# Conditioned trunk block with S5, SSD and gating mixers plus feed-forward

A Trainium2 kernel in Tile, and a series of changes to it. Each change is traced through the code, then its result is given.

The kernel normalises the tokens in three tiles, keeps each as a high and a low float32r part in `hi` and `lo`, and projects them with three matmuls per contraction block in `mm3`. Python generators (`adaln`, `s5_prep_all`, `right`, `outputs`) let the code interleave the modulation matmuls, the S5 preparation and the two SSD directions on the five engines. Intermediate results pass through DRAM tiles such as `z_d`, `y_d` and `m5_d`; `mixed_tile` gathers them, `out_slab` adds the gated projection into `acc`, and a second norm and a feed-forward stage follow. Every tag of a pool has a fixed number of slots, a tile takes its slot at its first write, and the slot passes on when all accessors of the earlier tile are done. The scheduler derives semaphore waits from the recorded reads and writes of the tiles.

## The kernel

This version passes the check below. Parts that the changes do not touch are left out, as marked.

~~~python
import math
from contextlib import ExitStack, contextmanager
import numpy as np
import concourse.bass as bass
import concourse.tile as tile
from concourse import mybir
from concourse._compat import with_exitstack
F32 = mybir.dt.float32
F32R = mybir.dt.float32r
ACT = mybir.ActivationFunctionType
ALU = mybir.AluOpType
PSUM = bass.MemoryType.PSUM
DRAM = bass.MemoryType.DRAM
D = 1024
KD = 8
NCTX = 256
NLAT = 1024
NT = NCTX + NLAT
TILES = [(0, 256), (256, 512), (768, 512)]
STREAM = [0, 1, 1]
DFF = 4096
EPS = 1e-6
XW = 1284
JP = 163
NCH = 10
TWO_PI = 2.0 * math.pi
PI_HI = 6.28125
PI_MID = 1.9350051879882812e-03
PI_LO = TWO_PI - PI_HI - PI_MID
MAGIC = 12582912.0
def xoff(c):
    return c * 128 + (4 if c >= 2 else 0)
@with_exitstack
def trunk_kernel(ctx: ExitStack, tc: tile.TileContext, I, O):
    nc = tc.nc
    V, S, G, T = nc.vector, nc.scalar, nc.gpsimd, nc.tensor
    def load(dst, src, eng=None):
        (eng or nc.sync).dma_start(out=dst, in_=src)
    def f32(ap):
        return ap.bitcast(F32)
    def tt(out, a, b, op, eng=V):
        eng.tensor_tensor(out=out, in0=a, in1=b, op=op)
    def stt(out, a, sc, b, op0, op1):
        V.scalar_tensor_tensor(out=out, in0=a, scalar=sc, in1=b, op0=op0, op1=op1)
    def act(out, in_, func, **kw):
        S.activation(out=out, in_=in_, func=func, **kw)
    def split(hi, lo, src):
        act(hi, src, ACT.Copy)
        tt(lo, src, f32(hi), ALU.subtract)
    def cmul(ore, oim, are, aim, bre, bim, t1, t2, eng):
        tt(t1, are, bre, ALU.mult, eng)
        tt(t2, aim, bim, ALU.mult, eng)
        tt(ore, t1, t2, ALU.subtract, eng)
        tt(t1, are, bim, ALU.mult, eng)
        tt(t2, aim, bre, ALU.mult, eng)
        tt(oim, t1, t2, ALU.add, eng)
    cst = ctx.enter_context(tc.tile_pool(name="cst", bufs=1))
    dram = ctx.enter_context(tc.tile_pool(name="dram", bufs=1, space=DRAM))
    big = ctx.enter_context(tc.tile_pool(name="big", bufs=1))
    wp = ctx.enter_context(tc.tile_pool(name="wp", bufs=2))
    u_d = dram.tile([256, NT], F32, name="u_d")
    mix_d = dram.tile([256, NT], F32, name="mix_d")
    z_d = dram.tile([512, NT], F32, name="z_d")
    y_d = dram.tile([512, NT], F32, name="y_d")
    xbc_d = dram.tile([2, 4, 128, XW], F32, name="xbc_d")
    m5_d = dram.tile([256, NT], F32, name="m5_d")
    u5_d = dram.tile([16, 8, 16, JP], F32, name="u5_d")
    y5_d = dram.tile([16, 8, 16, 161], F32, name="y5_d")
    kt_d = dram.tile([16, 8, 16, 128], F32, name="kt_d")
    yc_d = dram.tile([8, 128, 576], F32, name="yc_d")
    xt_d = dram.tile([8, 128, 512], F32, name="xt_d")
    et_d = dram.tile([8, 128, 784], F32, name="et_d")
    rows_d = dram.tile([2, 80, 128], F32, name="rows_d")
    pk1 = cst.tile([128, PK1_N], F32, name="pk1")
    load(pk1, I["pk1"])
    pk2 = cst.tile([128, PK2_N], F32, name="pk2")
    def field(name, pk3=None):
        t, tab = (pk1, PK1) if name in PK1 else (pk2, PK2) if name in PK2 else (pk3, PK3)
        o, shape = tab[name]
        n = int(np.prod(shape))
        v = t[:, o:o + n]
        if len(shape) == 2:
            v = v.rearrange("p (a b) -> p a b", a=shape[0])
        return v
# ... lines 85 to 88 left out
    ones = cst.tile([128, 128], F32, name="ones")
    G.memset(ones, 1.0)
    epst = cst.tile([128, 1], F32, name="epst")
    G.memset(epst, EPS)
    mod = cst.tile([128, 48, 2], F32, name="mod")
    gs1 = cst.tile([128, 8, 2], F32, name="gs1")
    gs2 = cst.tile([128, 8, 2], F32, name="gs2")
    cwh = cst.tile([128, 8, 5], F32, name="cwh")
    cbh = cst.tile([128, 8], F32, name="cbh")
    glubh = cst.tile([128, 2], F32, name="glubh")
    nega = cst.tile([128, 16], F32, name="nega")
    ps = ctx.enter_context(tc.tile_pool(name="ps", bufs=1, space=PSUM))
    psw = [None]
    @contextmanager
    def banks(name):
        with tc.tile_pool(name=name, bufs=1, space=PSUM) as psw[0]:
            yield
    psA = ExitStack()
    psA.enter_context(banks("psA"))
    def bank(tag, bufs=1):
        return (psw[0] if tag[0] == "w" else ps).tile([128, 512], F32, tag=tag, name=f"ps_{tag}", bufs=bufs)
    sc = cst.tile([128, 8, 32], F32, name="sc")
    V.memset(sc, 0.0)
    th = cst.tile([128, 8, 2], F32, name="thc")
# ... lines 113 to 117 left out
    def big_tiles(t):
        n = TILES[t][1]
        hi[t] = big.tile([128, KD, n], F32R, tag=f"hi{t}", name=f"hi{t}")
        lo[t] = big.tile([128, KD, n], F32R, tag=f"lo{t}", name=f"lo{t}")
    def adaln(q, wtile, W=1024):
        n = W // 4
        J = n // 128
        pa = bank("ad")[:, 0:n]
        for k in range(8):
            w = wtile()
            load(w, I["ada_w"][k * 128:(k + 1) * 128, q * W:(q + 1) * W])
            for i in range(4):
                T.matmul(pa[32 * i:32 * i + 32, :], lhsT=sc[:, k, :],
                         rhs=w[:, i * n:(i + 1) * n], start=(k == 0), stop=(k == 7))
            if k < 7:
                yield
        rw = cst.tile([128, 256], F32, tag="adar", name="adar", bufs=1)[:, 0:n]
        S.copy(rw, pa)
        pt = bank("ad")[:, 0:n]
        for j in range(J):
            T.transpose(pt[:, j * 128:(j + 1) * 128], rw[:, j * 128:(j + 1) * 128], ident)
        cs = slice(q * 4 * J, (q + 1) * 4 * J)
        tt(mod[:, cs, :].rearrange("p (i j) s -> p i j s", i=4),
           pt.rearrange("p (j i z) -> p i j z", j=J, i=4)[:, :, :, 0:2],
           adab[:, cs].rearrange("p (i j) -> p i j", i=4).unsqueeze(3).to_broadcast([128, 4, J, 2]),
           ALU.add)
        yield
    def rstd(pss_ap, r_ap, n):
        act(r_ap, pss_ap, ACT.Sqrt, scale=1.0 / n, bias=epst)
        V.reciprocal(out=r_ap, in_=r_ap)
    def rows_rstd(sq, n, d, tag="ad", bufs=1):
        nb = n // 128
        rt = cst.tile([128, 4], F32, tag="rt", name="rt", bufs=3)[:, 0:nb]
        p = bank(tag, bufs)
        for j in range(nb):
            for i, q in enumerate(sq):
                T.matmul(p[:, j:j + 1], lhsT=q[:, j * 128:(j + 1) * 128], rhs=ones[:, 0:1],
                         start=(i == 0), stop=(i == len(sq) - 1))
        rstd(p[:, 0:nb], rt, d)
        p = bank(tag, bufs)
        for j in range(nb):
            T.matmul(p[:, j * 128:(j + 1) * 128], lhsT=rt[:, j:j + 1].to_broadcast([128, 128]), rhs=ident,
                     start=True, stop=True)
        return p[:, 0:n]
    def wslab(src, eng=None):
        raw = wp.tile([128, 8, 128], F32, tag="wraw", name="wraw", bufs=2)
        load(raw, src.rearrange("(k p) m -> p k m", p=128), eng)
        wh = wp.tile([128, 8, 128], F32R, tag="wh", name="wh", bufs=2)
        wl = wp.tile([128, 8, 128], F32R, tag="wl", name="wl", bufs=2)
        split(wh, wl, raw)
        return wh, wl
    def mm3(out, wh, wl, xh, xl, nk):
        for k in range(nk):
            T.matmul(out, lhsT=wh(k), rhs=xh(k), start=(k == 0), stop=False)
            T.matmul(out, lhsT=wh(k), rhs=xl(k), start=False, stop=False)
            T.matmul(out, lhsT=wl(k), rhs=xh(k), start=False, stop=(k == nk - 1))
    def proj_tile(t, w):
        p = bank("mm", 2)
        n = TILES[t][1]
        mm3(p[:, :n], lambda k: w[0][:, k, :], lambda k: w[1][:, k, :],
            lambda k: hi[t][:, k, :], lambda k: lo[t][:, k, :], KD)
        return p[:, :n]
    evp = ctx.enter_context(tc.tile_pool(name="evp", bufs=1))
    pcv = ctx.enter_context(tc.tile_pool(name="pcv", bufs=1))
    p1 = ctx.enter_context(tc.tile_pool(name="p1", bufs=1))
    def xbt(name, shape, dt=F32):
        return p1.tile(shape, dt, tag="xb", name=name, bufs=2)
    def cvt(name, shape, dt=F32):
        return pcv.tile(shape, dt, tag="cv", name=name, bufs=2)
    def ev(name, dt=F32):
        return evp.tile([128, 512], dt, tag="ev", name=name, bufs=7)
    BLK = [(t, o) for t in range(3) for o in range(0, TILES[t][1], 256)]
    xb_ = []
    def x_block(i, px):
        t, o = BLK[i]
        if i == 2:
            x = big.tile([128, KD, 256], F32, tag="hi2", name="x2")
        else:
            x = px.tile([128, KD, 256], F32, tag="x", name="x", bufs=2)
        c0 = TILES[t][0] + o
        load(x, I["xT"].rearrange("(k p) n -> p k n", p=128)[:, :, c0:c0 + 256])
        xb_.append(x)
    def x_stats(i):
        t, o = BLK[i]
        sq = []
        for j in range(4):
            sq.append(ev("sq").rearrange("p (a n) -> p a n", a=2))
            act(sq[j], xb_[i][:, 2 * j:2 * j + 2], ACT.Square)
        r = ev("r")[:, 0:256]
        S.copy(r, rows_rstd([q[:, a] for q in sq for a in range(2)], 256, D))
        return r
    def x_norm(i, r):
        t, o = BLK[i]
        if o == 0:
            big_tiles(t)
        s = STREAM[t]
        for k in range(KD):
            h, l = hi[t][:, k, o:o + 256], lo[t][:, k, o:o + 256]
            x = xb_[i][:, k]
            stt(x, x, gs1[:, k, s:s + 1], r, ALU.mult, ALU.mult)
            act(h, x, ACT.Identity, bias=mod[:, k, s:s + 1])
            stt(l, x, mod[:, k, s:s + 1], f32(h), ALU.add, ALU.subtract)
    def ada_norm1():
        stage = []
        for tag in ("hi2", "lo2", "hi1", "lo1"):
            st_ = big.tile([128, 4, 1024], F32, tag=tag, name="adaw")
            stage += [st_[:, i, :] for i in range(4)]
        for q in (1, 0):
            for _ in adaln(q, lambda: stage.pop(0)):
                pass
        stt(gs1, mod[:, 8:16, :], 1.0, g1.unsqueeze(2).to_broadcast([128, 8, 2]), ALU.add, ALU.mult)
    s5h0, s5dd = field("h0"), field("s5dd")
    s5rho = cst.tile([128, 16], F32, name="s5rho")
    s5fin = cst.tile([128, 2, 2, 8], F32, name="s5fin")
    def s5_tables(pool, tmp):
        def tl(name, shape=(128, 16)):
            return tmp.tile(list(shape), F32, name=name)
        R = {}
        c = pool.tile([128, 2, 8, 16], F32, name="s5c")
        bb = pool.tile([128, 2, 2, 8, 16], F32, name="bb")
        pwy = pool.tile([128, 2, 8, 2, 9], F32, name="pwy")
        pwx = pool.tile([128, 2, 8, 2, 8], F32, name="pwx")
        el = pool.tile([128, 2, 16, 17], F32, name="el")
        eh = pool.tile([128, 2, 16, 9], F32, name="eh")
        pk3 = tmp.tile([128, PK3_N], F32, name="pk3")
        load(pk3, I["pk3"])
        lre, lim, st = field("lamre", pk3), field("lamim", pk3), tl("step")
        b = field("b5", pk3).rearrange("p r (g c) -> p r g c", g=8)
        c0 = field("c5", pk3).rearrange("p r (g c) -> p r g c", g=8)
# ... lines 247 to 257 left out
        for cc in (PI_HI, PI_MID, PI_LO):
            stt(xi, k, -cc, xi, ALU.mult, ALU.add)
        PI_F = float(np.nextafter(np.float32(math.pi), np.float32(0)))
        V.tensor_scalar(out=xi, in0=xi, scalar1=-PI_F, scalar2=PI_F, op0=ALU.max, op1=ALU.min)
# ... lines 262 to 266 left out
        ph = tmp.tile([128, 2, 16], F32, name="ph")
        act(ph[:, 0], xc, ACT.Sin)
        act(ph[:, 1], xi, ACT.Sin)
        lb = tmp.tile([128, 2, 16], F32, name="lb")
# ... lines 271 to 280 left out
        cf = tmp.tile([128, 2, 16], F32, name="cf")
# ... lines 282 to 289 left out
        ta = tmp.tile([128, 2, 8, 16], F32, name="ta_")
        tb = tmp.tile([128, 2, 8, 16], F32, name="tb_")
# ... lines 292 to 296 left out
        pw = tmp.tile([128, 2, 16, 9], F32, name="pw")
# ... lines 298 to 301 left out
        tp1 = tmp.tile([128, 16, 8], F32, name="tp1")
        tp2 = tmp.tile([128, 16, 8], F32, name="tp2")
# ... lines 304 to 316 left out
        gp1 = tmp.tile([128, 16, 8], F32, name="gp1")
        gp2 = tmp.tile([128, 16, 8], F32, name="gp2")
        u = [ph, tmp.tile([128, 2, 16], F32, name="pha"), tmp.tile([128, 2, 16], F32, name="phb")]
# ... lines 320 to 339 left out
    def s5_prep(pool, R, gp, pk, bds):
        E = G
        c, bb, pwy, pwx = R["c"], R["bb"], R["pwy"], R["pwx"]
        Y = pool.tile([128, 2, 2, 9, 16], F32, tag="Y", name="Y", bufs=1)
        A = pool.tile([128, 2, 18, 16], F32, tag="pA", name="pA", bufs=1)
        B = pool.tile([128, 2, 18, 16], F32, tag="pB", name="pB", bufs=1)
# ... lines 346 to 352 left out
        yz = pool.tile([128, 2, 288], F32, tag="yz", name="yz", bufs=1)
# ... lines 354 to 358 left out
        AB = wp.tile([128, 8, 128], F32, tag="wraw", name="AB", bufs=2).rearrange("p a b -> p (a b)")
        A2, B2 = [AB[:, i * 512:(i + 1) * 512].rearrange("p (r d k c) -> p r d k c", r=2, d=2, k=8) for i in range(2)]
        for d in range(2):
            Bb = bb[:, :, d, gp].unsqueeze(2).to_broadcast([128, 2, 8, 16])
            for i, t_ in enumerate((A2, B2)):
                P = pwx[:, i, gp, d].unsqueeze(1).unsqueeze(3).to_broadcast([128, 2, 8, 16])
# ... lines 365 to 368 left out
        X = A2
# ... lines 370 to 374 left out
        xT_ = pool.tile([128, 512], F32, tag="xT_", name="xT_", bufs=1)
# ... lines 376 to 388 left out
        Et = pool.tile([128, 2, 2, 196], F32, tag="Et", name="Et", bufs=1)
        ea = pool.tile([128, 2, 8, 16], F32, tag="pA", name="ea", bufs=1)
        eb = pool.tile([128, 2, 8, 16], F32, tag="pB", name="eb", bufs=1)
        dg = lambda z, i: z[:, i].rearrange("p (d g) k -> p d g k", d=2)[:, :, gp]
        L = [dg(el, i)[:, :, 0:16].unsqueeze(2).to_broadcast([128, 2, 8, 16]) for i in range(2)]
        H = [dg(eh, i)[:, :, 0:8].unsqueeze(3).to_broadcast([128, 2, 8, 16]) for i in range(2)]
# ... lines 395 to 401 left out
    def s5_taps(pool, pk, hf):
        kt = pool.tile([128, 240], F32, tag="kt", name="kt", bufs=1)
        S.copy(kt[:, 112:240], pk[:, 0:128])
        S.copy(kt[:, 0:112], pk[:, 128:240])
        tt(kt[:, 112:128], kt[:, 112:128], pk[:, 240:256], ALU.add)
        for tau in range(8):
            load(kt_d[hf * 8:(hf + 1) * 8, tau].rearrange("g c n -> g c n"), kt[:, (7 - tau) * 16:(7 - tau) * 16 + 128], nc.scalar)
    def s5_prep_all(pool, R):
        bds = [pool.tile([128, 2, 2, 32], F32, name=f"bd{i}") for i in range(2)]
        for z in bds:
            G.memset(z, 0.0)
        for hf in range(2):
            pk = bank("w", 5)
            for a in range(4):
                s5_prep(pool, R, hf * 4 + a, pk, bds)
                if a < 3:
                    yield
            s5_taps(pool, pk, hf)
            yield
    def s5_in_start(m):
        us = cvt("us", [128, 8, JP])
        for pad in (0, 33, 162):
            G.memset(us[:, :, pad:pad + 1], 0.0)
        return us
    def s5_in_tile(t, w, us):
        p = proj_tile(t, w)
        if t == 0:
            S.copy(us[:, :, 1:33], p.rearrange("p (j t) -> p t j", t=8))
        else:
            S.copy(us[:, :, 34:162].rearrange("p t (w j) -> p t w j", j=2)[:, :, :, t - 1],
                   p.rearrange("p (t w) -> p t w", t=8))
    def s5_in_store(m, us):
        for tau in range(8):
            load(u5_d[m * 8:(m + 1) * 8, tau], us[:, tau, :], nc.scalar)
    def s5_main(pool, gp, s5zm):
        u2 = pool.tile([128, 2, JP], F32, tag="u2", name="u2", bufs=3)
        load(u2, u5_d[gp * 2:gp * 2 + 2].rearrange("g t c j -> (t c) g j"))
        M = pool.tile([128, 2, 128], F32, tag="M", name="M", bufs=3)
        load(M, kt_d[gp * 2:gp * 2 + 2].rearrange("g t c n -> (t c) g n"))
        Y = pool.tile([128, 2, 2, 9, 16], F32, tag="Y", name="Y", bufs=3)
        load(Y.rearrange("p a d k c -> p (a d k c)"), yc_d[gp])
        XT = pool.tile([128, 2, 2, 128], F32, tag="XT", name="XT", bufs=3)
        load(XT.rearrange("p d r s -> p (d r s)"), xt_d[gp])
        Et = pool.tile([128, 2, 2, 196], F32, tag="Et", name="Et", bufs=3)
        load(Et.rearrange("p a b c -> p (a b c)"), et_d[gp])
        Hs = []
        for d in range(2):
# ... lines 449 to 459 left out
            sa = pool.tile([128, 2, JP], F32, tag="sa", name="sa", bufs=2)
            sb = pool.tile([128, 2, JP], F32, tag="sb", name="sb", bufs=2)
            tt(sa, pS, eb_[0], ALU.mult)
            tt(sb, pS, eb_[1], ALU.mult)
            P = pool.tile([128, 2, JP], F32, tag="P", name="P", bufs=2)
# ... lines 465 to 468 left out
            am = pool.tile([128, 2, JP], F32, tag="am", name="am", bufs=2)
            act(am, s5zm, ACT.Copy, scale=s5rho[:, ix:ix + 1])
            Gt = pool.tile([128, 2, JP], F32, tag="Gt", name="Gt", bufs=2)
# ... lines 472 to 475 left out
            Ht = pool.tile([128, 2, JP], F32, tag="Ht", name="Ht", bufs=4)
            ha = pool.tile([128, 2, JP], F32, tag="ha", name="ha", bufs=2)
            hb = pool.tile([128, 2, JP], F32, tag="hb", name="hb", bufs=2)
# ... lines 479 to 490 left out
        y2 = pool.tile([128, 2, 161], F32, tag="y2", name="y2", bufs=2)
# ... lines 492 to 501 left out
    def s5_glu():
        gw = ev("gw").rearrange("p (k m) -> p k m", k=2)
        load(gw, I["gluw"].rearrange("(k p) m -> p k m", p=128), nc.scalar)
        yf = []
        for k in range(2):
            y = cvt("yf", [128, 8, 161])
            for g in range(8):
                load(y[g * 16:(g + 1) * 16], y5_d[k * 8 + g].rearrange("t c j -> c t j"))
            act(y, y, ACT.Gelu_apprx_tanh)
            yf.append(y)
        for m in range(2):
            mo = xbt("mo", [128, NT])
            mc = mo[:, 0:NCTX].rearrange("p (j t) -> p t j", t=8)
            ml = mo[:, NCTX:].rearrange("p (j t w) -> p t w j", j=2, t=8)
            for t0, tn in ((0, 3), (3, 3), (6, 2)):
                pg = bank("mm", 2)[:, 0:tn * 161]
                for k in range(2):
                    T.matmul(pg, lhsT=gw[:, k, m * 128:(m + 1) * 128],
                             rhs=yf[k][:, t0:t0 + tn, :].rearrange("p t j -> p (t j)"), start=(k == 0), stop=(k == 1))
                sg = ev("sg")[:, 0:tn * 161]
                act(sg, pg, ACT.Tanh, scale=0.5, bias=glubh[:, m:m + 1])
                s3 = sg.rearrange("p (t j) -> p t j", t=tn)
                yk = yf[m][:, t0:t0 + tn, :]
                stt(mc[:, t0:t0 + tn, :], s3[:, :, 0:32], 1.0, yk[:, :, 0:32], ALU.add, ALU.mult)
                stt(ml[:, t0:t0 + tn], s3[:, :, 33:161].rearrange("p t (w j) -> p t w j", j=2), 1.0,
                    yk[:, :, 33:161].rearrange("p t (w j) -> p t w j", j=2), ALU.add, ALU.mult)
            load(m5_d[m * 128:(m + 1) * 128, :], mo)
    dtr = cst.tile([128, NCH, 16], F32, name="dtr")
# ... lines 530 to 534 left out
    vss = cst.tile([128, NCH], F32, name="vss")
    vr = cst.tile([128, NCH], F32, name="vr")
    def v_weights(pool, half):
        wvh = pool.tile([128, 4, 272], F32R, name=f"wvh{half}")
        wvl = pool.tile([128, 4, 272], F32R, name=f"wvl{half}")
        for q in range(2):
            raw = wp.tile([128, 8, 128], F32, tag="wraw", name="wraw", bufs=2)
            r2 = raw.rearrange("p a b -> p (a b)")[:, 0:544].rearrange("p (k m) -> p k m", k=2)
            k0 = half * 4 + q * 2
            src = I["w_in"][k0 * 128:(k0 + 2) * 128, :].rearrange("(k p) m -> p k m", p=128)
            load(r2[:, :, 0:256], src[:, :, 1808:2064])
            load(r2[:, :, 256:272], src[:, :, 1536:1552])
            split(wvh[:, 2 * q:2 * q + 2, :], wvl[:, 2 * q:2 * q + 2, :], r2)
        return wvh, wvl
    va = []
    def vdt(c, wv):
        t = 0 if c < 2 else (1 if c < 6 else 2)
        o = c * 128 - TILES[t][0]
        p = bank("mm", 2)
        mm3(p[:, :272], lambda k: hi[t][:, k, o:o + 128], lambda k: lo[t][:, k, o:o + 128],
            lambda k: wv[k // 4][0][:, k % 4, :], lambda k: wv[k // 4][1][:, k % 4, :], KD)
        if c % 5 == 0:
            va.append(xbt("va", [128, 5, 256]))
        S.copy(va[c // 5][:, c % 5, :], p[:, 0:256])
        V.tensor_copy(out=dtr[:, c, :], in_=p[:, 256:272])
    def sgu_mix():
# ... lines 561 to 566 left out
        for c in range(NCH):
# ... lines 568 to 574 left out
            for a in range(2):
                stt(mx[:, a, :], pm[:, a * 128:(a + 1) * 128], sgug[:, a:a + 1], sgub[:, a, :], ALU.mult, ALU.add)
            load(mix_d.rearrange("(a p) n -> p a n", p=128)[:, :, c * 128:(c + 1) * 128], mx)
    DTD = cst.tile([128, 2, 80], F32, name="DTD")
    col = cst.tile([128, 2, 80], F32, name="col")
    wdec = cst.tile([128, 2, 80], F32, name="wdec")
    dtot = cst.tile([128, 2, 80], F32, name="dtot")
    def dt_chain():
        def small(name, shape):
            t_ = ev(name)[:, 0:160]
            return t_.rearrange("p (a b) -> p a b", a=shape[1])
        x = small("dtx", [128, NCH, 16])
        tt(x, dtr, dtb.unsqueeze(1).to_broadcast([128, NCH, 16]), ALU.add)
        e = small("dte", [128, NCH, 16])
        act(e, x, ACT.Abs)
# ... lines 590 to 602 left out
        for d in range(2):
            stt(DTD[:, d, :].rearrange("p (c h) -> p c h", h=8), x[:, :, d * 8:(d + 1) * 8], 0.0,
                ln[:, :, d * 8:(d + 1) * 8], ALU.max, ALU.add)
        dta = small("dta", [128, 2, 80])
        for d in range(2):
            tt(dta[:, d, :].rearrange("p (c h) -> p c h", h=8), DTD[:, d, :].rearrange("p (c h) -> p c h", h=8),
               nega[:, d * 8:(d + 1) * 8].unsqueeze(1).to_broadcast([128, NCH, 8]), ALU.mult)
        pc = bank("ad")
        for i, (m, d) in enumerate(((0, 0), (1, 1), (2, 0), (3, 1))):
            T.matmul(pc[:, i * 80:(i + 1) * 80], lhsT=tri[:, m, :], rhs=dta[:, d, :], start=True, stop=True)
        T.matmul(pc[:, 320:480], lhsT=ones, rhs=dta.rearrange("p d c -> p (d c)"), start=True, stop=True)
        S.copy(col[:, 0], pc[:, 0:80])
        act(col[:, 1], pc[:, 80:160], ACT.Copy, scale=-1.0)
        act(wdec.rearrange("p d c -> p (d c)"), pc[:, 160:320], ACT.Exp)
# ... lines 617 to 621 left out
        rws = ev("rws")[:, 0:256].rearrange("p (d q) -> p d q", d=2)
        S.copy(rws[0:80, :, :].rearrange("p d q -> p (d q)"), pr[0:80, 0:256])
        load(rows_d.rearrange("d c q -> c d q"), rws[0:80, :, :])
    def u_slab(m):
        w = wslab(I["w_in"][:, 1552 + m * 128:1552 + (m + 1) * 128])
        for t, (t0, n) in enumerate(TILES):
            p = proj_tile(t, w)
            us = ev("ue")[:, :n]
            act(us, p, ACT.Gelu_apprx_tanh)
            load(u_d[m * 128:(m + 1) * 128, t0:t0 + n], us, nc.scalar)
    def z_slab(m):
        w = wslab(I["w_in"][:, m * 128:(m + 1) * 128])
        for t, (t0, n) in enumerate(TILES):
            p = proj_tile(t, w)
            zs = ev("ze")[:, :n]
            act(zs, p, ACT.Tanh, scale=0.5)
            stt(zs, zs, 1.0, p, ALU.add, ALU.mult)
            load(z_d[m * 128:(m + 1) * 128, t0:t0 + n], zs)
    def xbc_slab(m):
        w = wslab(I["w_in"][:, 512 + m * 128:512 + (m + 1) * 128])
        xr = cvt("xr", [128, XW + 4])
        G.memset(xr[:, 0:2], 0.0)
        G.memset(xr[:, 258:262], 0.0)
        G.memset(xr[:, 1286:1288], 0.0)
        for t, (t0, n) in enumerate(TILES):
            p = proj_tile(t, w)
            o = 2 + t0 + (4 if t else 0)
            S.copy(xr[:, o:o + n], p)
        acc = xbt("xbc", [128, XW])
        act(acc, xr[:, 0:XW], ACT.Identity, scale=cwh[:, m, 0:1], bias=cbh[:, m:m + 1])
        for j in range(1, 5):
            stt(acc, xr[:, j:j + XW], cwh[:, m, j:j + 1], acc, ALU.mult, ALU.add)
        th = xr[:, 0:XW]
        act(th, acc, ACT.Tanh)
        act(th, th, ACT.Identity, bias=ones[:, 0:1])
        tt(acc, th, acc, ALU.mult, G)
        g, a = (m // 2, m % 2) if m < 4 else (m % 2, m // 2)
        load(xbc_d[g, a], acc)
    def ssd_group(pool, g):
        hb = {1: None}
        def chunk_xbc(c, n):
            o = xoff(c)
            xc = pool.tile([128, 4, 128], F32, tag="xc", name="xc", bufs=3)[:, 0:n]
            load(xc, xbc_d[g, 0:n, :, o:o + 128].rearrange("a p n -> p a n"))
            return xc
        def scal(t, d, c):
            return t[:, d, c * 8 + g * 4:c * 8 + g * 4 + 4]
        def tok_major(xc):
            pt = bank("wa", 2)
            for a in range(3):
                T.transpose(pt[:, a * 128:(a + 1) * 128], xc[:, a], ident)
            bt = pool.tile([128, 128], F32, tag="bt", name="bt", bufs=2)
            S.copy(bt, pt[:, 256:384])
            return pt[:, 0:256].rearrange("p (h e) -> p h e", h=4), bt, pt[:, 384:512]
        def new_state(tag, bufs, d, c, px, bt, h, name):
            xw = pool.tile([128, 4, 64], F32, tag="xw", name="xw", bufs=2)
            tt(xw, px, scal(wdec, d, c).unsqueeze(2).to_broadcast([128, 4, 64]), ALU.mult, V if d else G)
            pst = bank("ws")[:, 0:256]
            T.matmul(pst, lhsT=bt, rhs=xw.rearrange("p h e -> p (h e)"), start=True, stop=True)
            hn = pool.tile([128, 256], F32, tag=tag, name=name, bufs=bufs)
            if h is None:
                S.copy(hn, pst)
            else:
                v4 = lambda z: z.rearrange("p (h e) -> p h e", h=4)
                tt(v4(hn), v4(h), scal(dtot, d, c).unsqueeze(2).to_broadcast([128, 4, 64]), ALU.mult, G)
                tt(hn, hn, pst, ALU.add)
            return hn
        def init(d, tag, bufs):
            h = pool.tile([128, 256], F32, tag=tag, name="h0", bufs=bufs)
            load(h, I["ssd0"][:, d * 512 + g * 256:d * 512 + (g + 1) * 256])
            return h
        def right():
            px, bt, _ = tok_major(chunk_xbc(1, 3))
            hb[0] = new_state(f"hb{g}", 9, 1, 1, px, bt, None, "hb")
            yield
            px, bt, _ = tok_major(chunk_xbc(0, 3))
            hbf = new_state("hf", 2, 1, 0, px, bt, hb[0], "hbf")
            load(O["ssdo"][:, 512 + g * 256:512 + (g + 1) * 256], hbf)
            hb[9] = init(1, f"hb{g}", 9)
            yield
            for c in range(9, 2, -1):
                px, bt, _ = tok_major(chunk_xbc(c, 3))
                hb[c - 1] = new_state(f"hb{g}", 9, 1, c, px, bt, hb[c], "hb")
                yield
        def outputs():
            hf = None
            for c in range(NCH):
                if c == 2:
                    load(O["ssdo"][:, g * 256:(g + 1) * 256], hf)
                    hf = init(0, "hf", 2)
                xc = chunk_xbc(c, 4)
                rb = pool.tile([128, 2, 4, 128], F32, tag="rb", name="rb", bufs=3)
                load(rb, rows_d[:, c * 8 + g * 4:c * 8 + g * 4 + 4, :].partition_broadcast(128))
                cf, cbk = scal(col, 0, c), scal(col, 1, c)
                er = pool.tile([128, 2, 2, 128], F32, tag="er", name="er", bufs=3)
                for par in range(2):
                    rs = slice(par * 64, (par + 1) * 64)
                    act(er[rs], rb[rs].rearrange("p d (a e) q -> p d a e q", e=2)[:, :, :, par], ACT.Exp)
                for hh in range(4):
                    act(rb[:, 1, hh], rb[:, 1, hh], ACT.Identity, bias=cbk[:, hh:hh + 1])
                    stt(rb[:, 1, hh], rb[:, 0, hh], cf[:, hh:hh + 1], rb[:, 1, hh], ALU.subtract, ALU.min)
                act(rb[:, 1], rb[:, 1], ACT.Exp)
                px, bt, pcb = tok_major(xc)
                T.matmul(pcb, lhsT=xc[:, 2], rhs=xc[:, 3], start=True, stop=True)
                cm = pool.tile([128, 2, 128], F32, tag="cm", name="cm", bufs=2)
                tt(cm, pcb.unsqueeze(1).to_broadcast([128, 2, 128]), tri[:, 0:2], ALU.mult)
                for d, E in ((0, V), (1, G)):
                    tt(rb[:, d], rb[:, 1], cm[:, d].unsqueeze(1).to_broadcast([128, 4, 128]), ALU.mult, E)
                xd = pool.tile([128, 2, 4, 64], F32, tag="xd", name="xd", bufs=2)
                tt(xd, px.unsqueeze(1).to_broadcast([128, 2, 4, 64]),
                   DTD[:, :, c * 8 + g * 4:c * 8 + g * 4 + 4].unsqueeze(3).to_broadcast([128, 2, 4, 64]), ALU.mult)
                py = bank("wb", 2)[:, 0:256].rearrange("p (a q) -> p a q", a=2)
                for a in range(2):
                    T.matmul(py[:, a, :], lhsT=diagd[:, 2 * g + a, :], rhs=xc[:, a], start=True, stop=False)
                    for d in range(2):
                        for par in range(2):
                            T.matmul(py[par * 64:(par + 1) * 64, a, :], lhsT=xd[:, d, 2 * a + par],
                                     rhs=rb[:, d, 2 * a + par], start=False, stop=(d == 1))
                hs_ = (hf, hb[c])
                dirs = [d for d in range(2) if hs_[d] is not None]
                po = bank("wb", 2).rearrange("p (d a q) -> p d a q", d=2, a=2)
                for d in dirs:
                    for a in range(2):
                        T.matmul(po[:, d, a], lhsT=hs_[d][:, a * 128:(a + 1) * 128], rhs=xc[:, 3], start=True, stop=True)
                ds = slice(dirs[0], dirs[-1] + 1)
                tt(er[:, ds], po[:, ds], er[:, ds], ALU.mult)
                tt(cm, er[:, dirs[0]], py, ALU.add)
                if len(dirs) == 2:
                    tt(cm, cm, er[:, 1], ALU.add, G)
                load(y_d[g * 256:(g + 1) * 256].rearrange("(a p) n -> p a n", p=128)[:, :, c * 128:(c + 1) * 128], cm)
                if c < NCH - 1:
                    hf = new_state("hf", 2, 0, c, xd[:, 0], bt, hf, "hf")
                yield
        return right(), outputs()
    gate1, sh2, gate2 = mod[:, 16:24, :], mod[:, 24:32, :], mod[:, 40:48, :]
    def mixed_tile(t):
        t0, n = TILES[t]
        big_tiles(t)
        sq = ev("sq")[:, :n]
        yg = []
        for k in range(4):
            y, z = ev("y")[:, :n], ev("z")[:, :n]
            load(y, y_d[k * 128:(k + 1) * 128, t0:t0 + n])
            load(z, z_d[k * 128:(k + 1) * 128, t0:t0 + n])
            stt(y, z, 0.5, y, ALU.mult, ALU.mult)
            act(z if k else sq, y, ACT.Square)
            if k:
                tt(sq, sq, z, ALU.add, G)
            yg.append(y)
        for k in range(2):
            u, mx = ev("u")[:, :n], ev("mx")[:, :n]
            load(u, u_d[k * 128:(k + 1) * 128, t0:t0 + n])
            load(mx, mix_d[k * 128:(k + 1) * 128, t0:t0 + n])
            tt(u, u, mx, ALU.mult)
            split(hi[t][:, 4 + k, :], lo[t][:, 4 + k, :], u)
        for k in range(2):
            m5 = ev("m5")[:, :n]
            load(m5, m5_d[k * 128:(k + 1) * 128, t0:t0 + n])
            act(hi[t][:, 6 + k, :], m5, ACT.Copy, scale=0.5)
            stt(lo[t][:, 6 + k, :], m5, 0.5, f32(hi[t][:, 6 + k, :]), ALU.mult, ALU.subtract)
        r = ev("r")[:, :n]
        S.copy(r, rows_rstd([sq], n, 512, *(("mm", 2) if t < 2 else ("ad", 1))))
        for k in range(4):
            stt(yg[k], yg[k], ssdg[:, k:k + 1], r, ALU.mult, ALU.mult)
            split(hi[t][:, k, :], lo[t][:, k, :], yg[k])
    def acc_tile(m):
        a = (cvt if m < 2 else xbt if m < 4 else p2t)("acc", [128, NT])
        load(a, I["xT"][m * 128:(m + 1) * 128, :], nc.sync)
        return a
    def out_slab(m, tiles):
        w = wslab(I["w_out"][:, m * 128:(m + 1) * 128])
        for t in tiles:
            p = proj_tile(t, w)
            t0, n = TILES[t]
            a = acc[m][:, t0:t0 + n]
            s = STREAM[t]
            stt(a, p, gate1[:, m, s:s + 1], a, ALU.mult, ALU.add)
    with tc.tile_pool(name="pv", bufs=1) as pv, tc.tile_pool(name="p5", bufs=1) as p5, ExitStack() as stk:
        px = stk.enter_context(tc.tile_pool(name="px", bufs=1))
        x_block(0, px)
        with tc.tile_pool(name="p5t", bufs=1) as p5t:
            R5 = s5_tables(p5, p5t)
        p5w = stk.enter_context(tc.tile_pool(name="p5w", bufs=1))
        r = x_stats(0)
        wv = [v_weights(pv, 0)]
        ada_norm1()
        wv.append(v_weights(pv, 1))
        x_norm(0, r)
        x_block(1, px)
        x_block(2, px)
        w5 = [wslab(I["w_in"][:, 2064 + m * 128:2192 + m * 128], nc.scalar) for m in range(2)]
        us = [s5_in_start(m) for m in range(2)]
        x_block(3, px)
        x_block(4, px)
        load(pk2, I["pk2"])
        prep = s5_prep_all(p5w, R5)
        rs = {i: x_stats(i) for i in (1, 2)}
        for i in range(1, 5):
            x_norm(i, rs[i])
            next(prep)
            if i < 3:
# ... lines 823 to 837 left out
    with tc.tile_pool(name="p5m", bufs=1) as p5m:
        s5zm = p5m.tile([128, 2, JP], F32, name="s5zm")
# ... lines 840 to 857 left out
    with tc.tile_pool(name="pd", bufs=1) as pd, banks("psB"):
        diagd = pd.tile([128, 4, 128], F32, name="diagd")
# ... lines 860 to 862 left out
        ada = (x for q in range(4, 12) for x in adaln(q, lambda: pd.tile([128, 512], F32, tag="aw", name="aw", bufs=2), 512))
        def step(n):
            for _ in range(n):
                next(ada, None)
        def drain(g):
            for _ in g:
                pass
        drain(right0)
        for m in (2, 3, 5, 7):
            xbc_slab(m)
        for c, _ in enumerate(out0):
            step(3)
            if c >= 5:
                next(right1, None)
                next(right1, None)
        drain(right1)
        z_slab(0)
        z_slab(1)
        s5_glu()
        for c, _ in enumerate(out1):
            if c == 0:
                z_slab(2)
                z_slab(3)
            step(4)
            if c in (2, 6):
                mixed_tile(c // 4)
        step(64)
        stt(gs2, mod[:, 32:40, :], 1.0, g2.unsqueeze(2).to_broadcast([128, 8, 2]), ALU.add, ALU.mult)
        acc = [acc_tile(m) for m in range(4)]
        for m in range(4):
            out_slab(m, (0, 1))
    p2 = ctx.enter_context(tc.tile_pool(name="p2", bufs=1))
    ctx.enter_context(banks("psC"))
    def p2t(name, shape):
        return p2.tile(shape, F32, tag="acc", name=name, bufs=4)
    def norm2_stats(t):
        t0, n = TILES[t]
        ring = [z[:, i, :n] for z in (p2.tile([128, 2, 512], F32, tag="w2l", name="sqa", bufs=2),
                                      p2.tile([128, 2, 512], F32, tag="w2l", name="sqb", bufs=2)) for i in (0, 1)]
        tot = ring[0]
        for k in range(KD):
            sq = ring[1 + k % 3] if k else tot
            act(sq, acc[k][:, t0:t0 + n], ACT.Square)
            if k:
                tt(tot, tot, sq, ALU.add, G)
        return rows_rstd([tot], n, D)
    def norm2_apply(t, r):
        t0, n = TILES[t]
        s = STREAM[t]
        big_tiles(t)
        for k in range(KD):
            tm = ev("tm")[:, :n]
            stt(tm, acc[k][:, t0:t0 + n], gs2[:, k, s:s + 1], r, ALU.mult, ALU.mult)
            act(hi[t][:, k, :], tm, ACT.Identity, bias=sh2[:, k, s:s + 1])
            stt(lo[t][:, k, :], tm, sh2[:, k, s:s + 1], f32(hi[t][:, k, :]), ALU.add, ALU.subtract)
    acc += [acc_tile(m) for m in range(4, KD)]
    mixed_tile(2)
    for m in range(4, 8):
        out_slab(m, (0, 1))
    for t in (0, 1):
        norm2_apply(t, norm2_stats(t))
    for m in range(8):
        out_slab(m, (2,))
    def ffn1_start(i):
        w = wslab(I["w1"][:, i * 128:(i + 1) * 128])
        hh = p2.tile([128, NT], F32R, tag="hh", name="hh", bufs=2)
        hl = p2.tile([128, NT], F32R, tag="hl", name="hl", bufs=2)
        return w, hh, hl
    def ffn1(h, tiles):
        w, hh, hl = h
        for t in tiles:
            t0, n = TILES[t]
            p = proj_tile(t, w)
            r = ev("rl")[:, :n]
            act(r, p, ACT.Relu)
            act(r, r, ACT.Square)
            split(hh[:, t0:t0 + n], hl[:, t0:t0 + n], r)
    def w2_rows(i):
        raw = wp.tile([128, 8, 128], F32, tag="wraw", name="wraw", bufs=2).rearrange("p a b -> p (a b)")
        load(raw, I["w2"][i * 128:(i + 1) * 128, :])
        wh = p2.tile([128, D], F32R, tag="w2h", name="w2h", bufs=2)
        wl = p2.tile([128, D], F32R, tag="w2l", name="w2l", bufs=2)
        split(wh, wl, raw)
        return wh, wl
    def ffn2(hw, m, t0, n):
        p = bank("w", 5)[:, :n]
        sl = slice(m * 128, (m + 1) * 128)
        for j, (h, w) in enumerate(hw):
            xh, xl = h[1][:, t0:t0 + n], h[2][:, t0:t0 + n]
            T.matmul(p, lhsT=w[0][:, sl], rhs=xh, start=(j == 0), stop=False)
            T.matmul(p, lhsT=w[0][:, sl], rhs=xl, start=False, stop=False)
            T.matmul(p, lhsT=w[1][:, sl], rhs=xh, start=False, stop=(j == len(hw) - 1))
        a = acc[m][:, t0:t0 + n]
        s = int(t0 >= NCTX)
        stt(a, p, gate2[:, m, s:s + 1], a, ALU.mult, ALU.add)
    def final_norm(t0):
        tags = [("hi0", "lo0"), ("hi1", "hi1"), ("lo1", "lo1"), ("hi2", "hi2"), ("lo2", "lo2")][t0 // 256]
        last = t0 == NT - 256
        if t0:
            z = big.tile([128, 2, KD, 256], F32, tag=tags[0], name="fin")
            sq, o = z[:, 0], z[:, 1]
        else:
            sq, o = [big.tile([128, KD, 256], F32, tag=g_, name="fin") for g_ in tags]
# ... lines 966 to 982 left out
    NF = DFF // 128
# ... lines 984 to 1004 left out
_OUT = {"yT": (D, NT), "ssdo": (128, 1024), "s5o": (2, 128, 2, 8)}
def _pack(fields):
    tab, o = {}, 0
    for n, shape in fields:
        tab[n] = (o, shape)
        o += int(np.prod(shape))
    return tab, o
# ... lines 1012 to 1016 left out
def layout(inp):
    f = {k: np.asarray(v) for k, v in inp.items()}
    def col(v, n):
        return v.reshape(n, 128).T
    def sg(v):
        return v.reshape(2, 8, 2, 64).transpose(2, 3, 0, 1).reshape(128, 16)
    def sb(v):
        return v.reshape(8, 2, 64, 16).transpose(1, 2, 0, 3).reshape(128, 8, 16)
    k, q = np.arange(128)[:, None], np.arange(128)[None, :]
    tri = np.stack([k <= q, k >= q, k > q, k < q], axis=1).astype(np.float32)
    def rows(v):
        return np.broadcast_to(v.reshape(1, -1), (128, v.size))
    P = dict(
# ... lines 1030 to 1041 left out
        s5dd=np.tile(f["s5_d"][0].reshape(16, 16).T, (8, 1)),
        ident=np.eye(128, dtype=np.float32), tri=tri,
    )
    def pack(tab):
        return np.concatenate([np.ascontiguousarray(P[n]).reshape(128, -1) for n in tab], axis=1)
    A = dict(
# ... lines 1048 to 1054 left out
def unlayout(r):
    yT = np.asarray(r["yT"]).T
    ssd = np.asarray(r["ssdo"]).reshape(128, 2, 8, 64).transpose(1, 2, 3, 0)
    s5 = np.asarray(r["s5o"]).reshape(2, 2, 64, 2, 8).transpose(0, 3, 4, 1, 2).reshape(2, 2, 16, 64)
    return (np.ascontiguousarray(yT[None, :NCTX]), np.ascontiguousarray(yT[None, NCTX:]),
            np.ascontiguousarray(ssd[None, None]), np.ascontiguousarray(s5[0][None, None]),
            np.ascontiguousarray(s5[1][None, None]))
def kernel(**inputs):
    import concourse.bacc as _bacc
    import concourse.tile as _tile
    from concourse.bass_utils import run_bass_kernel_spmd as _run
    nc = _bacc.Bacc("TRN2", target_bir_lowering=False, num_devices=1)
    arrays = layout(inputs)
    I = {n: nc.dram_tensor(n, a.shape, mybir.dt.from_np(a.dtype), kind="ExternalInput").ap() for n, a in arrays.items()}
    O = {n: nc.dram_tensor(n, s, F32, kind="ExternalOutput").ap() for n, s in _OUT.items()}
    with _tile.TileContext(nc, schedule_with_timeline_sim=True) as tc:
        trunk_kernel(tc, I, O)
    r = _run(nc, [arrays], core_ids=[0])
    return unlayout(r.results[0])
~~~

## The check

Each version is built for the chip and then run in the instruction-level simulator with its race detector on. The run must end, and the outputs must be finite and agree with the reference within bounds. A version can fail by a data race (a PSUM bank conflict among them), a semaphore race, a deadlock, NaN or inf, wrong values, a read of memory that it has not written, or a refusal by the build. The simulator fills memory that was never written with NaN and refuses most reads of bytes that still belong to an earlier tile. Tile gives a tile its slot at its first write; tiles of one tag take their slots in the order in which the code first writes them, while other ready work may be reordered; a deadlock over slots is found when the kernel is built.

## Change 1, to the kernel above

~~~diff
--- before.py
+++ after.py
@@ -713,7 +713,7 @@
                 rb = pool.tile([128, 2, 4, 128], F32, tag="rb", name="rb", bufs=3)
                 load(rb, rows_d[:, c * 8 + g * 4:c * 8 + g * 4 + 4, :].partition_broadcast(128))
                 cf, cbk = scal(col, 0, c), scal(col, 1, c)
-                er = pool.tile([128, 2, 2, 128], F32, tag="er", name="er", bufs=3)
+                er = pool.tile([128, 2, 2, 128], F32, tag="er", name="er", bufs=2)
                 for par in range(2):
                     rs = slice(par * 64, (par + 1) * 64)
                     act(er[rs], rb[rs].rearrange("p d (a e) q -> p d a e q", e=2)[:, :, :, par], ACT.Exp)
@@ -745,10 +745,11 @@
                         T.matmul(po[:, d, a], lhsT=hs_[d][:, a * 128:(a + 1) * 128], rhs=xc[:, 3], start=True, stop=True)
                 ds = slice(dirs[0], dirs[-1] + 1)
                 tt(er[:, ds], po[:, ds], er[:, ds], ALU.mult)
-                tt(cm, er[:, dirs[0]], py, ALU.add)
+                e_ = er[:, dirs[0]]
+                tt(e_, e_, py, ALU.add)
                 if len(dirs) == 2:
-                    tt(cm, cm, er[:, 1], ALU.add, G)
-                load(y_d[g * 256:(g + 1) * 256].rearrange("(a p) n -> p a n", p=128)[:, :, c * 128:(c + 1) * 128], cm)
+                    tt(e_, e_, er[:, 1], ALU.add, G)
+                load(y_d[g * 256:(g + 1) * 256].rearrange("(a p) n -> p a n", p=128)[:, :, c * 128:(c + 1) * 128], e_)
                 if c < NCH - 1:
                     hf = new_state("hf", 2, 0, c, xd[:, 0], bt, hf, "hf")
                 yield
~~~

The change cuts `er` from three buffers to two and forms each chunk's output in a slice of `er`, which is then stored to `y_d`, instead of in `cm`. Two things are to be checked: whether `e_` selects the right slice of `er` when `dirs` holds only one direction, and whether an `er` slot is reused only after the store to `y_d` has read it.

`outputs` starts with `hf = None` and `hb` holds `1: None`, so chunk 0 has `dirs` = [1], chunk 1 has [0], and chunks 2 to 9 have [0, 1]. In chunk 0 `ds` is `slice(1, 2)`, the multiply fills `er[:, 1]`, and `er[:, dirs[0]]` is that slice. In chunk 1 both name index 0. With two directions `e_` is `er[:, 0]`, while `er[:, 1]` keeps its product until the GpSimd add reads it. `e_` and `py` are both [128, 2, 128], so the selection is right in all three cases.

The accessors of one `er` tile are two Exp activations, the multiply by `po`, the one or two adds, and now the store to `y_d`. The slot is released after the last of them, so the Exp of chunk c+2 waits for the store of chunk c to complete. That store depends only on work that stands earlier in the code: chunks up to c, their loads and `hb` states already issued. The two slots therefore rotate without a circle, and `cm` keeps just the masks that both products read.

Verdict: it passes the check.

Result: the version passed the check.

## Change 2, to the kernel above

~~~diff
--- before.py
+++ after.py
@@ -879,6 +879,8 @@
         z_slab(0)
         z_slab(1)
         s5_glu()
+        acc = []
+        ow = iter(())
         for c, _ in enumerate(out1):
             if c == 0:
                 z_slab(2)
@@ -897,8 +899,8 @@
         return p2.tile(shape, F32, tag="acc", name=name, bufs=4)
     def norm2_stats(t):
         t0, n = TILES[t]
-        ring = [z[:, i, :n] for z in (p2.tile([128, 2, 512], F32, tag="w2l", name="sqa", bufs=2),
-                                      p2.tile([128, 2, 512], F32, tag="w2l", name="sqb", bufs=2)) for i in (0, 1)]
+        ring = [p2.tile([128, 2, 512], F32, tag="w2l", name="sqa", bufs=2)[:, i, :n] for i in (0, 1)]
+        ring += [p2.tile([128, 2, 512], F32, tag="w2l", name="sq", bufs=2)[:, i, :n] for i in (0, 1)]
         tot = ring[0]
         for k in range(KD):
             sq = ring[1 + k % 3] if k else tot
~~~

The change rebuilds `ring` in `norm2_stats` with a `p2.tile` call inside each list comprehension, and adds `acc = []` and an unused iterator `ow` before the `out1` loop. Two things are to be checked: whether the `w2l` tiles behind `ring` that are live together fit that tag's two slots, and whether `acc` holds its intended tiles before `out_slab` and `norm2_stats` index it.

Each comprehension evaluates `p2.tile` once per `i`, so `ring` is made of slices of four separate tiles, all with `tag="w2l"` and `bufs=2`. In `norm2_stats(0)` the activation at k = 0 writes `ring[0]`, which is `tot`, and takes the first slot. At k = 1 the index `1 + k % 3` is 2, and `ring[2]` takes the second. At k = 2 the index is 3, so the Square into `ring[3]` needs a third slot.

`tot` is released after `rows_rstd([tot], n, D)` reads it, behind all seven adds. `ring[2]` is used again at k = 4 and k = 7, so its last reader is the k = 7 add. Every add reads and rewrites `tot`, so the k = 7 add follows the k = 2 add, and that one needs `ring[3]`. Both holders wait for the tile that waits for them, and the circle is closed at build time.

`acc = []` is rebound to four tiles before `out_slab` indexes it and extended to eight before `norm2_stats`, so that place holds.

Verdict: it deadlocks.

Result: the version deadlocked.

~~~text
DeadlockException: Deadlock detected!
Tile sq_6398 (needed by I-6402, InstActivation from kernel.py::46) is waiting for a slot of tag 'w2l' of pool 'p2' (bufs=2); all of that tag's slots are held by sq_6397, sqa_6395.
Tile wraw_7265 (needed by I-7266, InstDMACopy from kernel.py::38) is waiting for a slot of tag 'wraw' (without tag= or offset=, a tile's tag is its name) of pool 'wp' (bufs=2); all of that tag's slots are held by wraw_7041, wraw_7167.
Tile wh_7169 (needed by I-7171, InstActivation from kernel.py::46) is waiting for a slot of tag 'wh' (without tag= or offset=, a tile's tag is its name) of pool 'wp' (bufs=2); all of that tag's slots are held by wh_6781, wh_6789.
If the tiles on a line above must be live at the same time, raise bufs= for their tag or give some of them another tag.
[cut]
~~~

## Change 3, to the kernel above

~~~diff
--- before.py
+++ after.py
@@ -203,8 +203,10 @@
         for j in range(4):
             sq.append(ev("sq").rearrange("p (a n) -> p a n", a=2))
             act(sq[j], xb_[i][:, 2 * j:2 * j + 2], ACT.Square)
+        for j in (0, 2):
+            tt(sq[j], sq[j], sq[j + 1], ALU.add, G)
         r = ev("r")[:, 0:256]
-        S.copy(r, rows_rstd([q[:, a] for q in sq for a in range(2)], 256, D))
+        S.copy(r, rows_rstd([q[:, a] for q in (sq[0], sq[2]) for a in range(2)], 256, D))
         return r
     def x_norm(i, r):
         t, o = BLK[i]
~~~

The change makes `x_stats` add the four squared tiles pairwise in place on GpSimd and pass two tiles instead of four to `rows_rstd`. Two things are to be checked: whether the slices of `sq[0]` and `sq[2]` together count each of the `KD` blocks exactly once, and whether the `ev` tiles live at once, including the retained `r`, fit the seven slots.

`sq[j]` holds the squares of blocks 2j and 2j+1 in its slices 0 and 1. The loop `for j in (0, 2)` turns the slices of `sq[0]` into blocks 0+2 and 1+3, and those of `sq[2]` into 4+6 and 5+7. `rows_rstd` accumulates four matmuls per column against `ones[:, 0:1]`, so all eight blocks of 128 partitions enter once and the divisor `D` = 1024 fits. The adds work within each partition on SBUF, which GpSimd can reach, and the matmuls wait for them because they read the written tiles.

One `x_stats` call takes five `ev` tiles: four squares and `r`. `sq[1]` and `sq[3]` are last read by the adds, `sq[0]` and `sq[2]` by the first matmul loop of `rows_rstd`; none of these readers needs a later `ev` tile. In the back-to-back calls for blocks 1 and 2, the squares of block 1 are freed without waiting for block 2. With `sguw` and `sgub`, which `sgu_mix` reads later, one retained `r` and four squares make seven, which is the slot count; the `r` of block 0 is last read by `x_norm(0, r)`, which stands before these calls.

Verdict: it passes the check.

Result: the version passed the check.

## Change 4, to the kernel above

~~~diff
--- before.py
+++ after.py
@@ -871,10 +871,11 @@
         for m in (2, 3, 5, 7):
             xbc_slab(m)
         for c, _ in enumerate(out0):
-            step(3)
+            step(6)
             if c >= 5:
                 next(right1, None)
                 next(right1, None)
+        step(4)
         drain(right1)
         z_slab(0)
         z_slab(1)
~~~

The change advances `ada` six steps per `out0` chunk instead of three and adds `step(4)` after that loop, leaving the later `step` calls in place. Two things are to be checked: whether all eight `adaln` parts fill their `mod` columns before `gate1`, `gs2` and `gate2` need them, and whether the `ad` bank and `aw` slots stay free of conflict with the interleaved work.

`ada` chains q = 4 to 11, and each `adaln` yields seven times for k = 0 to 6 and once after its write to `mod`: 8 steps per q, 64 in all. `outputs` yields 10 times, so the loop makes 60 steps and `step(4)` makes 64. The last of them passes the write of q = 11. With `W` = 512 each q fills four columns, so columns 16:48 are complete, covering `gate1` (16:24), `sh2` (24:32), the input of `gs2` (32:40) and `gate2` (40:48). Their readers all stand later in the code, and the later `step` calls find an exhausted generator, which `next(ada, None)` accepts.

Between the first and last step the code issues only `outputs` and `right1` beside `ada`, and they use the tags `wa`, `ws` and `wb`. The one `ad` bank therefore passes only from `pa`, through `S.copy(rw, pa)`, to `pt`, and to the next q after the add into `mod`. An `aw` slot is freed by the four matmuls that read it, which besides its load need only `sc` and `pa`. Both resources advance without waiting on SSD work.

Verdict: it passes the check.

Result: the version passed the check.

## Change 5, on top of change 1

~~~diff
--- before.py
+++ after.py
@@ -206,26 +206,27 @@
         r = ev("r")[:, 0:256]
         S.copy(r, rows_rstd([q[:, a] for q in sq for a in range(2)], 256, D))
         return r
-    def x_norm(i, r):
+    def x_norm(i, r, ks=range(KD)):
         t, o = BLK[i]
-        if o == 0:
+        if o == 0 and ks[0] == 0:
             big_tiles(t)
         s = STREAM[t]
-        for k in range(KD):
+        for k in ks:
             h, l = hi[t][:, k, o:o + 256], lo[t][:, k, o:o + 256]
             x = xb_[i][:, k]
             stt(x, x, gs1[:, k, s:s + 1], r, ALU.mult, ALU.mult)
             act(h, x, ACT.Identity, bias=mod[:, k, s:s + 1])
             stt(l, x, mod[:, k, s:s + 1], f32(h), ALU.add, ALU.subtract)
-    def ada_norm1():
-        stage = []
-        for tag in ("hi2", "lo2", "hi1", "lo1"):
-            st_ = big.tile([128, 4, 1024], F32, tag=tag, name="adaw")
-            stage += [st_[:, i, :] for i in range(4)]
-        for q in (1, 0):
-            for _ in adaln(q, lambda: stage.pop(0)):
+    def ada_norm1(half):
+        for u, tag in ((2 + half, ("hi2", "hi1")[half]), (half, ("lo2", "lo1")[half])):
+            st_ = big.tile([128, 8, 512], F32, tag=tag, name="adaw")
+            stage = [st_[:, i, :] for i in range(8)]
+            for _ in adaln(u, lambda: stage.pop(0), 512):
                 pass
-        stt(gs1, mod[:, 8:16, :], 1.0, g1.unsqueeze(2).to_broadcast([128, 8, 2]), ALU.add, ALU.mult)
+            if u > 1:
+                ks = slice(4 * half, 4 * half + 4)
+                stt(gs1[:, ks], mod[:, 4 * u:4 * u + 4, :], 1.0, g1[:, ks].unsqueeze(2).to_broadcast([128, 4, 2]),
+                    ALU.add, ALU.mult)
     s5h0, s5dd = field("h0"), field("s5dd")
     s5rho = cst.tile([128, 16], F32, name="s5rho")
     s5fin = cst.tile([128, 2, 2, 8], F32, name="s5fin")
@@ -629,9 +630,11 @@
             us = ev("ue")[:, :n]
             act(us, p, ACT.Gelu_apprx_tanh)
             load(u_d[m * 128:(m + 1) * 128, t0:t0 + n], us, nc.scalar)
-    def z_slab(m):
-        w = wslab(I["w_in"][:, m * 128:(m + 1) * 128])
-        for t, (t0, n) in enumerate(TILES):
+    def z_weights(m):
+        return wslab(I["w_in"][:, m * 128:(m + 1) * 128])
+    def z_slab(m, w, tiles):
+        for t in tiles:
+            t0, n = TILES[t]
             p = proj_tile(t, w)
             zs = ev("ze")[:, :n]
             act(zs, p, ACT.Tanh, scale=0.5)
@@ -653,8 +656,11 @@
             stt(acc, xr[:, j:j + XW], cwh[:, m, j:j + 1], acc, ALU.mult, ALU.add)
         th = xr[:, 0:XW]
         act(th, acc, ACT.Tanh)
-        act(th, th, ACT.Identity, bias=ones[:, 0:1])
-        tt(acc, th, acc, ALU.mult, G)
+        if m in (0, 1, 4, 6):
+            stt(acc, th, 1.0, acc, ALU.add, ALU.mult)
+        else:
+            act(th, th, ACT.Identity, bias=ones[:, 0:1])
+            tt(acc, th, acc, ALU.mult, G)
         g, a = (m // 2, m % 2) if m < 4 else (m % 2, m // 2)
         load(xbc_d[g, a], acc)
     def ssd_group(pool, g):
@@ -695,7 +701,7 @@
             hb[0] = new_state(f"hb{g}", 9, 1, 1, px, bt, None, "hb")
             yield
             px, bt, _ = tok_major(chunk_xbc(0, 3))
-            hbf = new_state("hf", 2, 1, 0, px, bt, hb[0], "hbf")
+            hbf = new_state("hbf", 1, 1, 0, px, bt, hb[0], "hbf")
             load(O["ssdo"][:, 512 + g * 256:512 + (g + 1) * 256], hbf)
             hb[9] = init(1, f"hb{g}", 9)
             yield
@@ -789,8 +795,10 @@
         a = (cvt if m < 2 else xbt if m < 4 else p2t)("acc", [128, NT])
         load(a, I["xT"][m * 128:(m + 1) * 128, :], nc.sync)
         return a
-    def out_slab(m, tiles):
-        w = wslab(I["w_out"][:, m * 128:(m + 1) * 128])
+    def out_weights(m):
+        return wslab(I["w_out"][:, m * 128:(m + 1) * 128])
+    def out_slab(m, tiles, w=None):
+        w = w or out_weights(m)
         for t in tiles:
             p = proj_tile(t, w)
             t0, n = TILES[t]
@@ -805,9 +813,11 @@
         p5w = stk.enter_context(tc.tile_pool(name="p5w", bufs=1))
         r = x_stats(0)
         wv = [v_weights(pv, 0)]
-        ada_norm1()
+        ada_norm1(0)
+        x_norm(0, r, range(4))
+        ada_norm1(1)
         wv.append(v_weights(pv, 1))
-        x_norm(0, r)
+        x_norm(0, r, range(4, KD))
         x_block(1, px)
         x_block(2, px)
         w5 = [wslab(I["w_in"][:, 2064 + m * 128:2192 + m * 128], nc.scalar) for m in range(2)]
@@ -877,20 +887,28 @@
                 next(right1, None)
                 next(right1, None)
         drain(right1)
-        z_slab(0)
-        z_slab(1)
+        for m in (0, 1):
+            z_slab(m, z_weights(m), (0, 1, 2))
         s5_glu()
         for c, _ in enumerate(out1):
             if c == 0:
-                z_slab(2)
-                z_slab(3)
+                wz = [z_weights(m) for m in (2, 3)]
+            if c in (0, 4):
+                for m in (2, 3):
+                    z_slab(m, wz[m - 2], (2,) if c else (0, 1))
+            if c == 7:
+                acc = [acc_tile(m) for m in range(4)]
+                wo = [out_weights(m) for m in range(2)]
+                for m in range(2):
+                    out_slab(m, (0,), wo[m])
             step(4)
             if c in (2, 6):
                 mixed_tile(c // 4)
         step(64)
         stt(gs2, mod[:, 32:40, :], 1.0, g2.unsqueeze(2).to_broadcast([128, 8, 2]), ALU.add, ALU.mult)
-        acc = [acc_tile(m) for m in range(4)]
-        for m in range(4):
+        for m in range(2):
+            out_slab(m, (1,), wo[m])
+        for m in (2, 3):
             out_slab(m, (0, 1))
     p2 = ctx.enter_context(tc.tile_pool(name="p2", bufs=1))
     ctx.enter_context(banks("psC"))
~~~

The change splits `ada_norm1` and the first `x_norm` into halves, spreads `z_slab` and `out_slab` work through the `out1` loop, gives `hbf` its own tag and alters some `xbc_slab` arithmetic. Two things are to be checked: whether each `ada_norm1` half writes the `gs1` and `mod` columns its `x_norm` half reads, and whether the held `wz`, `wo` and `hi`/`lo` tiles remain valid until their last `proj_tile`.

With `W` = 512 `adaln` writes `mod` columns 4u to 4u+3. `ada_norm1(0)` runs u = 2 and 0, filling 8:12 and 0:4, and forms `gs1[:, 0:4]`; `x_norm(0, r, range(4))` reads exactly k = 0 to 3. `ada_norm1(1)` runs u = 3 and 1, filling 12:16 and 4:8, for k = 4 to 7. Only the first half calls `big_tiles(0)`, so both write one `hi[0]`, `lo[0]` pair.

`wh` and `wl` have two slots each. `wz` holds them from c = 0 to c = 4 and `wo` from c = 7 to `out_slab(m, (1,), wo[m])`, with no other `wslab` call inside either span. `mixed_tile` rebinds `hi[0]` at c = 2 and `hi[1]` at c = 6, after the (0, 1) projections of c = 0; `hi[2]` still holds the normed input at c = 4. At c = 7, 58 `ada` steps have run and `gate1` needs 16.

The `hbf` tile adds 1 KiB per partition, against a 2 KiB `er` buffer fewer than the printed kernel has. `(th + 1) * acc` is the same product on one engine.

Verdict: it passes the check.

Result: the version passed the check.

## Change 6, on top of change 5

~~~diff
--- before.py
+++ after.py
@@ -701,7 +701,7 @@
             hb[0] = new_state(f"hb{g}", 9, 1, 1, px, bt, None, "hb")
             yield
             px, bt, _ = tok_major(chunk_xbc(0, 3))
-            hbf = new_state("hbf", 1, 1, 0, px, bt, hb[0], "hbf")
+            hbf = new_state("hf", 2, 1, 0, px, bt, hb[0], "hbf")
             load(O["ssdo"][:, 512 + g * 256:512 + (g + 1) * 256], hbf)
             hb[9] = init(1, f"hb{g}", 9)
             yield
@@ -719,7 +719,7 @@
                 rb = pool.tile([128, 2, 4, 128], F32, tag="rb", name="rb", bufs=3)
                 load(rb, rows_d[:, c * 8 + g * 4:c * 8 + g * 4 + 4, :].partition_broadcast(128))
                 cf, cbk = scal(col, 0, c), scal(col, 1, c)
-                er = pool.tile([128, 2, 2, 128], F32, tag="er", name="er", bufs=2)
+                er = pool.tile([128, 2, 2, 128], F32, tag="er", name="er", bufs=3)
                 for par in range(2):
                     rs = slice(par * 64, (par + 1) * 64)
                     act(er[rs], rb[rs].rearrange("p d (a e) q -> p d a e q", e=2)[:, :, :, par], ACT.Exp)
@@ -751,11 +751,10 @@
                         T.matmul(po[:, d, a], lhsT=hs_[d][:, a * 128:(a + 1) * 128], rhs=xc[:, 3], start=True, stop=True)
                 ds = slice(dirs[0], dirs[-1] + 1)
                 tt(er[:, ds], po[:, ds], er[:, ds], ALU.mult)
-                e_ = er[:, dirs[0]]
-                tt(e_, e_, py, ALU.add)
+                tt(cm, er[:, dirs[0]], py, ALU.add)
                 if len(dirs) == 2:
-                    tt(e_, e_, er[:, 1], ALU.add, G)
-                load(y_d[g * 256:(g + 1) * 256].rearrange("(a p) n -> p a n", p=128)[:, :, c * 128:(c + 1) * 128], e_)
+                    tt(cm, cm, er[:, 1], ALU.add, G)
+                load(y_d[g * 256:(g + 1) * 256].rearrange("(a p) n -> p a n", p=128)[:, :, c * 128:(c + 1) * 128], cm)
                 if c < NCH - 1:
                     hf = new_state("hf", 2, 0, c, xd[:, 0], bt, hf, "hf")
                 yield
~~~

The change returns `hbf` to the two-buffer tag `hf`, gives `er` three buffers, and forms the chunk output in `cm` again before the store to `y_d`. Two things are to be checked: whether `hbf` from `right1` and the running `hf` of `out0` can share two slots without blocking each other, and whether `cm` is overwritten only after both mask products have read it.

`right` yields after `hb[0]` and again after `hbf`, and the `out0` loop advances `right1` twice per body from c = 5. So `hbf` is first written between the `hf` of chunk 5 and that of chunk 6. It takes the slot of chunk 4's state, whose readers are the `po` matmuls of chunk 5 and the multiply in `new_state`, both earlier in the code. Chunk 6's state then needs the slot of `hbf`, whose last reader is the store to `O["ssdo"]`. That store and all inputs of `hbf` stand before chunk 6, so the waits run only backwards and neither blocks the other.

`cm` is written from `pcb` and `tri`, then read by the product on `V` for d = 0 and on `G` for d = 1. The new write `tt(cm, er[:, dirs[0]], py, ALU.add)` needs `py`, whose matmuls read `rb[:, d]` from both products, so both reads of `cm` are over. The store then reads `cm`, and chunk c+2 waits for it.

`er` gains 2 KiB per partition and `hbf` gives back 1 KiB, which restores the printed kernel's buffers for these tags.

Verdict: it passes the check.

Result: the version passed the check.

## Change 7, to the kernel above

~~~diff
--- before.py
+++ after.py
@@ -879,6 +879,8 @@
         z_slab(0)
         z_slab(1)
         s5_glu()
+        acc = []
+        ow = iter(())
         for c, _ in enumerate(out1):
             if c == 0:
                 z_slab(2)
@@ -897,8 +899,8 @@
         return p2.tile(shape, F32, tag="acc", name=name, bufs=4)
     def norm2_stats(t):
         t0, n = TILES[t]
-        ring = [z[:, i, :n] for z in (p2.tile([128, 2, 512], F32, tag="w2l", name="sqa", bufs=2),
-                                      p2.tile([128, 2, 512], F32, tag="w2l", name="sqb", bufs=2)) for i in (0, 1)]
+        ring = [p2.tile([128, 2, 512], F32, tag="w2l", name="sq", bufs=2)[:, i, :n] for i in (0, 1)]
+        ring += [p2.tile([128, 2, 512], F32, tag="w2l", name="sq", bufs=2)[:, i, :n] for i in (0, 1)]
         tot = ring[0]
         for k in range(KD):
             sq = ring[1 + k % 3] if k else tot
~~~

The change builds `ring` in `norm2_stats` from two comprehensions that each call `p2.tile` under the name `sq`, and adds an empty `acc` and an unused `ow` before the `out1` loop. Two things are to be checked: whether `tot` and the other `ring` tiles can be live together in the two `w2l` slots, and whether `acc` is filled before any later function indexes it.

`p2.tile` stands inside the comprehensions, in front of `[:, i, :n]`, so it runs for i = 0 and i = 1 in each: four tiles. The explicit `tag="w2l"` puts all of them on two slots, whatever `name="sq"` says. The loop visits `ring[0]` at k = 0, then by `1 + k % 3` the entries 2, 3, 1, 2, 3, 1, 2 for k = 1 to 7.

In the first call, for t = 0, `ring[0]` and `ring[2]` take the two slots at k = 0 and k = 1. At k = 2 the Square activation into `ring[3]` finds none. `ring[2]` stays in use through the add of k = 7, and `ring[0]` is `tot`, read last by the matmuls in `rows_rstd`. The adds form one chain, since `tt(tot, tot, sq, ALU.add, G)` reads what the add before it wrote. The add of k = 2 lies ahead of that of k = 7 and needs `ring[3]`. No slot can come free, so the build stops in a deadlock.

`acc` holds four tiles by the first `out_slab` and eight by `norm2_stats`; `ow` is never read. That place is in order.

Verdict: it deadlocks.

Result: the version deadlocked.

~~~text
DeadlockException: Deadlock detected!
Tile sq_6398 (needed by I-6402, InstActivation from kernel.py::46) is waiting for a slot of tag 'w2l' of pool 'p2' (bufs=2); all of that tag's slots are held by sq_6395, sq_6397.
Tile wraw_7265 (needed by I-7266, InstDMACopy from kernel.py::38) is waiting for a slot of tag 'wraw' (without tag= or offset=, a tile's tag is its name) of pool 'wp' (bufs=2); all of that tag's slots are held by wraw_7041, wraw_7167.
Tile wh_7169 (needed by I-7171, InstActivation from kernel.py::46) is waiting for a slot of tag 'wh' (without tag= or offset=, a tile's tag is its name) of pool 'wp' (bufs=2); all of that tag's slots are held by wh_6781, wh_6789.
If the tiles on a line above must be live at the same time, raise bufs= for their tag or give some of them another tag.
[cut]
~~~

## Change 8, to the kernel above

~~~diff
--- before.py
+++ after.py
@@ -879,14 +879,14 @@
         z_slab(0)
         z_slab(1)
         s5_glu()
+        acc = []
+        ow = iter(())
         for c, _ in enumerate(out1):
             if c == 0:
                 z_slab(2)
                 z_slab(3)
-            step(4)
             if c in (2, 6):
                 mixed_tile(c // 4)
-        step(64)
         stt(gs2, mod[:, 32:40, :], 1.0, g2.unsqueeze(2).to_broadcast([128, 8, 2]), ALU.add, ALU.mult)
         acc = [acc_tile(m) for m in range(4)]
         for m in range(4):
~~~

The change removes `step(4)` from the `out1` loop and the closing `step(64)`, and adds an empty `acc` and an unused iterator `ow`. Two things are to be checked: whether the remaining `step(3)` calls in the `out0` loop run `ada` far enough to write every `mod` column that `gs2`, `sh2` and `gate2` use, and whether `ada` leaves the `ad` bank free for later `rows_rstd` calls.

`ada` chains q = 4 to 11, and each `adaln` yields 8 times, the last time after its write to four `mod` columns: 64 steps in all. The `out0` loop has 10 chunks, so `step(3)` gives 30. q = 4, 5 and 6 use 24 of them and fill columns 16:28; the other six leave q = 7 suspended after k = 5. Nothing else advances `ada` while `pd` is open, so the writes of columns 28:48 are not issued.

`stt(gs2, mod[:, 32:40, :], 1.0, ...)` therefore reads eight columns that were never filled. `sh2` lacks 28:32 and `gate2` all of 40:48, but `norm2_apply` needs `gs2` first and `ffn2` comes later, so the read for `gs2` is met first. `norm2_apply` scales all eight blocks by `gs2`, so the fault is real.

The suspended q = 7 leaves 24 matmuls in `pa`. They are its last accessors, so the `ad` slot is released, and the Trainium skill's page "PSUM — Partial Sum Buffer" states that the next starting matmul clears the written bits of its bank and quadrants. No slot wait blocks that place, though the group in `pa` never reaches its `stop`.

Verdict: it reads memory that it has not written, or goes out of bounds.

Result: the version read memory that it had not written, or went out of bounds.

~~~text
RuntimeError: Attempt to read data for sbuf tensor mod_86 (id: 10) accessed memory that's uninitialized
~~~
